# A change to a kernel

A Trainium2 kernel in raw Bass. Each change is traced through the code before it is run; then its result is given, and at the end why.

## The inputs

From the reference program:

~~~python
D_MODEL = 2048
BATCH = 1
SEQ = 256
DEPTH = 1
CHUNK = 64
N_META = 16
ATT_HEADS = 16
ATT_HEAD_DIM = 128
ATT_WIDTH = ATT_HEADS * ATT_HEAD_DIM
CONV_WIDTH = D_MODEL
CONV_GROUPS = 16
CONV_K = 3
Q_BLOCK = 128
EPS = 1e-6
_IN_SIZES = (ATT_WIDTH, ATT_WIDTH, ATT_WIDTH, ATT_HEADS, ATT_WIDTH,
             CONV_WIDTH, CONV_WIDTH, CONV_WIDTH, CONV_WIDTH, D_MODEL, D_MODEL)
N_IN = 4 * ATT_WIDTH + ATT_HEADS + 4 * CONV_WIDTH + 2 * D_MODEL
kernel_name = "fox_shortconv_gated_hybrid_block"
_drawn_inputs = setup_inputs
def setup_inputs(seed: int = 0) -> dict:
    key = jax.random.key(seed)
    ks = jax.random.split(key, 11)
    f32 = jnp.float32
    x = jax.random.normal(ks[0], (BATCH, SEQ, D_MODEL), f32)
    meta_tokens = jax.random.normal(ks[1], (N_META, D_MODEL), f32)
    norm_gain = 1.0 + 0.01 * jax.random.normal(ks[2], (DEPTH, D_MODEL), f32)
    w_in = jax.random.normal(ks[3], (DEPTH, D_MODEL, N_IN), f32) * D_MODEL ** -0.5
    b_f = (jnp.linspace(1.0, 6.0, ATT_HEADS, dtype=f32)[None, :]
           + 0.1 * jax.random.normal(ks[4], (DEPTH, ATT_HEADS), f32))
    conv_w = jax.random.normal(ks[5], (DEPTH, CONV_K, CONV_WIDTH), f32) * CONV_K ** -0.5
    w_att_o = jax.random.normal(ks[6], (DEPTH, ATT_WIDTH, D_MODEL), f32) * ATT_WIDTH ** -0.5
    w_conv_o = jax.random.normal(ks[7], (DEPTH, CONV_WIDTH, D_MODEL), f32) * CONV_WIDTH ** -0.5
    w_out = jax.random.normal(ks[8], (DEPTH, D_MODEL, D_MODEL), f32) * D_MODEL ** -0.5
    final_gain = 1.0 + 0.01 * jax.random.normal(ks[9], (D_MODEL,), f32)
    return {"x": x, "meta_tokens": meta_tokens, "norm_gain": norm_gain, "w_in": w_in,
            "b_f": b_f, "conv_w": conv_w, "w_att_o": w_att_o, "w_conv_o": w_conv_o,
            "w_out": w_out, "final_gain": final_gain}
def setup_inputs(seed=0):
    import zlib
    import numpy as np
    out = dict(_drawn_inputs(seed))
    spreads = {}
    factors = {}
    for name, (base, spread) in spreads.items():
        noise = np.random.default_rng([zlib.crc32(name.encode()), seed]).standard_normal(out[name].shape)
        drawn = base * np.exp(spread * noise) if base else spread * noise
        out[name] = __import__('jax').numpy.asarray(drawn.astype(out[name].dtype))
    for name, factor in factors.items():
        out[name] = (out[name] * factor).astype(out[name].dtype)
    return out
~~~

## The kernel

This version passes the check below. Parts that the changes do not touch are left out, as marked.

~~~python
from contextlib import ExitStack
import concourse.bass as bass
from concourse import mybir
F32 = mybir.dt.float32
F32R = mybir.dt.float32r
ALU = mybir.AluOpType
ACT = mybir.ActivationFunctionType
AX = mybir.AxisListType
P = 128
D = 2048
SEQ = 256
META = 16
TOK = META + SEQ
HEADS = 16
DH = 128
TAPS = 3
EPS = 1e-6
SCALE = DH ** -0.5
NEG = -1e30
KT = D // P
PAIRS = KT // 2
CONV_TOK = SEQ + TAPS - 1
ROW, ROW_PAD = 320, 64
COL_Q, COL_K, COL_V, COL_F = 0, D, 2 * D, 3 * D
COL_Z = COL_F + HEADS
COL_U, COL_GB, COL_GC, COL_ZC = COL_Z + D, COL_Z + 2 * D, COL_Z + 3 * D, COL_Z + 4 * D
COL_MA, COL_MC = COL_Z + 5 * D, COL_Z + 6 * D
UNIT = 1024
RAW, RING, LEAD = 4, 8, 5
UK = 4
PER = KT // UK
N_CONV, N_F, N_ATT, N_OUT = 4 * PER, 2, 3 * PER, 2 * KT
CONV_UNITS = N_CONV * PAIRS
GROUPS, GROUP_COLS = 6, 1024
GROUP_UNITS = (CONV_UNITS - N_CONV) // GROUPS
STEPS = KT // 2
A_AFTER = (0, 1, 2, 3, 4, 5, 6, 7)
B_AFTER = (9, 10, 11, 12, 13, 14, 15, 16)
STEP_AFTER = A_AFTER + B_AFTER
GROUP_SLOTS = GROUP_UNITS + 2 * len(STEP_AFTER)
CONV_RING, QUADS = 5, 3
HOSTED = GROUPS * 2 * len(STEP_AFTER)
F_K, F_LO = 8, 2 * HEADS
N_BRANCH = 2 * KT
U_F = CONV_UNITS + HOSTED
U_WC = U_F + N_F
U_ATT = U_WC + N_BRANCH
U_WA = U_ATT + N_ATT * PAIRS
U_OUT = U_WA + N_BRANCH
UNITS = U_OUT + N_OUT
OUT_STEP = 8
OUT_K = OUT_STEP // 2
HALF = 512
NB = D // HALF
NAT_K = UNIT // HALF
NAT = KT // NAT_K
K0 = META + P
SC = K0 + TOK
TAIL = 2 * META
LAST_Q = slice(4 * P - META, 4 * P)
HI, LO = 0, 1
OUT_BANK = (4, 0)
A, B, C, E = 0, 2, 4, 6
PROJECTIONS = 3
K_OF, Q_OF, V_OF = range(PROJECTIONS)
FREE_A = {"conv": 1, "wc": 1 + 2 * PAIRS, "att": 1 + 2 * PAIRS + NB // 2,
          "wa": 1 + 2 * PAIRS + NB // 2 + PROJECTIONS * PAIRS // 2,
          "out": 1 + 2 * PAIRS + NB + PROJECTIONS * PAIRS // 2}
FREE_B = FREE_A
FREE_C = {"f": 1, "att": 2, "out": 2 + 3 * PAIRS}
FREE_E = {"att": 1, "out": 1 + 2 * PAIRS}
def att_bank(i, which):
    return (A, B)[(PROJECTIONS * i + which) % 2]
def att_free(i, which):
    return FREE_A["att"] + (PROJECTIONS * i + which) // 2
# ... lines 76 to 78 left out
STAGE = {C11: 0, C12: 1, C21: 0, C22: 2}
def conv_slot(n):
    if n < N_CONV:
        return n
    if n >= N_CONV + GROUPS * GROUP_UNITS:
        return U_F + n - CONV_UNITS
    g, r = divmod(n - N_CONV, GROUP_UNITS)
    return N_CONV + GROUP_SLOTS * g + r + 2 * sum(after < r for after in STEP_AFTER)
def step_slot(g, step):
    return conv_slot(N_CONV + g * GROUP_UNITS + STEP_AFTER[step]) + 1
def hi_slot(c):
    return (c - U_F) % CONV_RING if c < U_F else (c + 5) % RING
def lo_slot(c):
    return (hi_slot(c) + 3) % RING
def slot_reused(c):
    return RING + c - (CONV_RING if c < U_F else RING) + 1
def position(n):
    return divmod(n - N_CONV, GROUP_UNITS) if N_CONV <= n else (-1, n)
def group_at(n, offset):
    g, r = divmod(n - N_CONV - offset, GROUP_UNITS)
    return g if r == 0 and 0 <= g < GROUPS else None
def steps_after(n):
    if not N_CONV <= n < N_CONV + GROUPS * GROUP_UNITS:
        return []
    g, r = position(n)
    return [(g, step) for step, after in enumerate(STEP_AFTER) if after == r]
# ... lines 105 to 109 left out
    for step, after in enumerate(STEP_AFTER):
        before = STEP_AFTER[step - 1] if step > 0 else -3
# ... lines 112 to 118 left out
def sums_made(g, step, part):
    per = STEPS + 3 * STEPS
    return g * per + (step + 1 if step < STEPS else STEPS + 3 * (step - STEPS) + part + 1)
def hybrid_block(nc, x, meta_tokens, norm_gain, w_in, b_f, conv_w, w_att_o, w_conv_o, w_out,
# ... lines 123 to 125 left out
    def region(name, size):
        nonlocal base
        at[name] = base
        base += size
        end[name] = base
# ... lines 131 to 138 left out
    def place(reg, name, shape, dtype=F32):
        t = nc.alloc_sbuf_tensor_at(name, shape, dtype, offset=at[reg])
        size = 4
        for s in shape[1:]:
            size *= s
        at[reg] += (size + 31) // 32 * 32
        assert at[reg] <= end[reg], name
        return t
# ... lines 147 to 164 left out
    minus_half = misc("minus_half", [P, 4])
    rstd = misc("rstd", [P, 4])
    nmax = misc("nmax", [P, 2, 2])
    smax = misc("smax", [P, 2, 2])
# ... lines 169 to 201 left out
    gates = nc.dram_tensor("gates_dram", (3, SEQ, D), F32, kind="Internal").ap()
# ... lines 203 to 243 left out
    with ExitStack() as ctx:
        ps = ctx.enter_context(nc.psum_tensor("ps", [P, 8, 512], F32))
        sem = lambda name: ctx.enter_context(nc.semaphore(name))
        x_landed = [[sem(f"x_landed{t}{c}") for c in range(2)] for t in range(2)]
        meta_landed = sem("meta_landed")
        warm = sem("warm")
        rows_landed = sem("rows_landed")
# ... lines 251 to 263 left out
        meta_rstd_turned, meta_gained = sem("meta_rstd_turned"), sem("meta_gained")
        chan_t, chan_done = sem("chan_t"), sem("chan_done")
        meta_turned, meta_scaled = sem("meta_turned"), sem("meta_scaled")
        meta_rounded, meta_split = sem("meta_rounded"), sem("meta_split")
# ... lines 268 to 299 left out
        M_STEP = 4
        GATE_STEP = 6
        CONV_STEPS = 4
        ATT_STEPS = 8
        FIRST_GATE_LOAD, FIRST_GATE_STEP = 5, 8
        Y_PIECES = [(0, slice(0, UNIT)), (0, slice(UNIT, D)),
                    (1, slice(0, UNIT)), (1, slice(UNIT, UNIT + HALF)), (1, slice(UNIT + HALF, D))]
        Y_READY = (2, 4, 6, 7, 8)
        Y_LAST = (1, 4)
        FOLDED = 4
        fold_t, fold_cols = Y_PIECES[FOLDED]
        H_BANKS, META_BANK, HALF_KT = 4, 6, KT // 2
        def y_bank(cols, t):
            return OUT_BANK[cols.start // UNIT] + 2 * t + cols.start % UNIT // HALF
        def half_kt(n):
            return slice(n * HALF_KT, (n + 1) * HALF_KT)
        def h_bank(k):
            return 2 + k % H_BANKS
        def nat_unit(first, nb, j):
            return first + nb * NAT + j
        def nat_bank(nb):
            return (A, B)[nb % 2]
        def quad(g, step):
            return (g * len(STEP_AFTER) + step) % QUADS
        def quad_fill(g, step):
            return ((g * len(STEP_AFTER) + step) // QUADS + 1) * 32
        def group_out(g, part):
            t, half = part // 2, part % 2
            col = g % 2 * GROUP_COLS + half * HALF
            return gates[g // 2, t * P:(t + 1) * P, col:col + HALF]
        def nat_cols(nb):
            return slice(nb * HALF, (nb + 1) * HALF)
        def m_tiles(nb):
            return slice(nb * KT // NB, (nb + 1) * KT // NB)
        def m_bank(nb):
            return A if nb == NB - 1 else C
        def turned_m(nb):
            return ps[:, m_bank(nb):m_bank(nb) + 2, :].rearrange("p b (k n) -> p (b k) n", n=SEQ)
        def z_turned_ps():
            return ps[:, C, :].rearrange("p (b n) -> p b n", n=SEQ)
        def f_weights(c):
            return w_hi[:, hi_slot(c), :].rearrange("p (k n) -> p k n", k=F_K)
        def f_raw(c):
            landed = c - HOSTED
            return w_raw[:, landed % RAW, :].rearrange("p (k n) -> p k n", k=F_K)
        def count(i, per, c):
            return c if i is None else i * per + c
        @block.sync
        def _(sp):
            def load(i, per, c, src, k=UK):
                sp.wait_ge(w_split, count(i, per, c + 1))
                dst = w_raw[:, c % RAW, :].rearrange("p (k n) -> p k n", k=k)
                sp.dma_start(dst, src).then_inc(w_landed[c % RAW], 16)
            def load_stage(first, sources):
                per = PER * len(sources)
                with sp.Fori(1, PAIRS + 1) as i:
                    for j in range(per):
                        w_k, col = sources[j // PER]
                        rows = slice(j % PER * UK, j % PER * UK + UK)
                        load(i, per, first + j - per,
                             w_k[:, rows, bass.ds(i * (2 * P) + (col - 2 * P), 2 * P)])
            def load_natural(first, w_k):
                for nb in range(NB):
                    for j in range(NAT):
                        load(None, 0, nat_unit(first, nb, j),
                             w_k[:, j * NAT_K:(j + 1) * NAT_K, nb * HALF:(nb + 1) * HALF], k=NAT_K)
            def load_conv(n):
                if n >= RAW:
                    sp.wait_ge(w_split, RAW + conv_slot(n - RAW) + 1)
                pair, j = divmod(n, N_CONV)
                col = (COL_U, COL_GC, COL_GB, COL_ZC)[j // PER] + pair * 2 * P
                rows = slice(j % PER * UK, j % PER * UK + UK)
                sp.dma_start(w_raw[:, n % RAW, :].rearrange("p (k n) -> p k n", k=UK),
                             w_in_k[:, rows, col:col + 2 * P]).then_inc(w_landed[n % RAW], 16)
            def load_quad(g, step):
                s = g * len(STEP_AFTER) + step
                if s >= QUADS:
                    before = divmod(s - QUADS, len(STEP_AFTER))
                    sp.wait_ge(w_split, RAW + step_slot(*before) + 2)
                q, k = quad(g, step), 2 * (step % STEPS)
                col = (COL_MC, COL_MA, COL_Z)[g // 2] + g % 2 * GROUP_COLS
                sp.dma_start(quads[:, q, 0, :], w_in_k[:, k, col:col + GROUP_COLS]).then_inc(quad_landed[q], 16)
                width = HALF if step < STEPS else GROUP_COLS
                sp.dma_start(quads[:, q, 1, 0:width], w_in_k[:, k + 1, col:col + width]
                             ).then_inc(quad_landed[q], 16)
# ... lines 385 to 415 left out
        def _(pool):
# ... lines 417 to 432 left out
            for n, (t, rows) in enumerate(((2, META), (0, P), (1, P))):
                pool.wait_ge(var_done, n + 1)
                nc.gpsimd.tensor_tensor(rstd[0:rows, t:t + 1], var[0:rows, t:t + 1], minus_half[0:rows, t:t + 1],
                                        ALU.pow).then_inc(rstd_done, 1)
            pool.wait_ge(consts, 2)
# ... lines 438 to 445 left out
            for t, n in enumerate(Y_LAST):
                pool.wait_ge(y_var, n + 1)
                nc.gpsimd.tensor_tensor(rstd[:, t:t + 1], y_mean[:, n:n + 1], minus_half[:, t:t + 1],
                                        ALU.pow).then_inc(y_rstd, 1)
        @block.scalar
        def _(act):
            def round_unit(i, per, c):
                landed = c - HOSTED if c >= U_F else c
                act.wait_ge(w_landed[c % RAW], count(i, per // RAW * 16, landed // RAW * 16 + 16))
                act.wait_ge(w_used, count(i, per, slot_reused(c)))
                if i is None and U_F <= c < U_F + N_F:
                    nc.scalar.copy(f_weights(c)[:, :, 0:F_LO], f_raw(c)[:, :, 0:F_LO]).then_inc(w_rounded, 1)
                else:
                    nc.scalar.copy(w_hi[:, hi_slot(c), :], w_raw[:, c % RAW, :]).then_inc(w_rounded, 1)
            act.dma_start(meta_nat[:], meta_tokens).then_inc(meta_landed, 16)
            act.dma_start(chan_rows[0:TAPS * KT, :], conv_w.rearrange("t (k p) -> (t k) p", p=P)
                          ).then_inc(rows_landed, 16)
# ... lines 463 to 466 left out
            for t in range(2):
# ... lines 468 to 472 left out
                if t == 0:
                    act.wait_ge(chan_t, 1)
                    nc.scalar.copy(chan[:], ps[:, 0, 0:(TAPS + 1) * KT].rearrange("p (t k) -> p t k", k=KT)
                                   ).then_inc(chan_done, 1)
            act.wait_ge(chan_done, 1)
            act.wait_ge(meta_scaled, 1)
            nc.scalar.copy(h[:, HI, :, 0:META], meta_t[:]).then_inc(meta_rounded, 1)
            round_unit(None, 0, 0)
            def scale_quarter(t, c):
                act.wait_ge(rstd_done, t + 2)
                cols = slice(c * D // 4, (c + 1) * D // 4)
                nc.scalar.activation(x_nat[:, t, cols], x_nat[:, t, cols], ACT.Copy,
                                     scale=rstd[:, t:t + 1]).then_inc(act_normed, 1)
            for k in range(KT):
                act.wait_ge(h_turned, k + 1)
# ... lines 488 to 499 left out
            def round_conv(n):
                c = conv_slot(n)
                act.wait_ge(w_landed[n % RAW], n // RAW * 16 + 16)
                act.wait_ge(w_used, slot_reused(c))
                nc.scalar.copy(w_hi[:, hi_slot(c), :], w_raw[:, n % RAW, :]).then_inc(w_rounded, 1)
# ... lines 505 to 521 left out
            def round_sum(n, src):
                act.wait_ge(s_made, {S1: 1, S3: 2, S2: 3, S4: 4}[n])
                nc.scalar.copy(s_hi[:, n, :, :], src).then_inc(s_rounded, 1)
            def store_gate(g, part, made):
                buffer = stage[STAGE[part]]
                act.wait_ge(made, g + 1)
                act.dma_start(group_out(g, part), buffer[:]).then_inc(gate_stored[part], 16)
# ... lines 529 to 609 left out
            def load_gate(which, name, nb):
                if nb > 0:
                    act.wait_ge(free[nat_bank(nb - 1)], FREE_A[name] + (nb - 1) // 2 + 1)
                else:
                    for part in range(4):
                        act.wait_ge(gate_stored[part], 2 * (which + 1) * 16)
                if nb == 0 and name == "wa":
                    act.wait_ge(pv_done, PAIRS)
                act.dma_start(gate_nat[:], gates[which].rearrange("(t p) n -> p t n", p=P)[:, :, nat_cols(nb)]
                              ).then_inc(gate_landed, 16)
            def make_gate(which, nb):
                act.wait_ge(gate_landed, (which * NB + nb + 1) * 16)
                nc.scalar.activation(gate_nat[:], gate_nat[:], ACT.Sigmoid).then_inc(gate_made, 1)
# ... lines 623 to 663 left out
                        finish_pair(i - 1, j)
                    if j == PER:
                        act.wait_ge(w_used, RING + U_ATT + i * N_ATT + j)
                        bank = att_bank(i, K_OF)
                        nc.scalar.copy(k_hi[:], ps[:, bank:bank + 2, 0:TOK]).then_inc(kq_rounded, 1)
                    if j == 2 * PER:
                        act.wait_ge(free[att_bank(i, Q_OF)], att_free(i, Q_OF) + 1)
                        nc.scalar.copy(q_hi[:], joined[:]).then_inc(kq_rounded, 1)
                    if j == 11:
                        act.wait_ge(att_step, i * ATT_STEPS + 2)
                        for b in range(2):
                            for t, keys in enumerate((slice(0, K0), slice(K0, SC))):
                                last = nc.scalar.activation(probs[:, b, keys], probs[:, b, keys], ACT.Exp,
                                                            bias=nmax[:, b, t:t + 1],
                                                            accum_out=den[:, b, t:t + 1])
                        last.then_inc(exp_done, 1)
                    if j == 3 * PER:
                        act.wait_ge(w_used, RING + U_ATT + i * N_ATT + j)
                        bank = att_bank(i, V_OF)
                        nc.scalar.copy(v_t[:], ps[:, bank:bank + 2, 0:2 * P])
                        nc.scalar.copy(v_tail_t[:], ps[:, bank:bank + 2, META:TOK].rearrange(
                            "p b (t n) -> p b t n", n=P)[:, :, :, P - META:P]).then_inc(free[bank], 1)
            def round_m(nb):
                act.wait_ge(m_turned, nb + 1)
                nc.scalar.copy(m_hi[:, m_tiles(nb), :], turned_m(nb)).then_inc(m_rounded, 1)
            for nb in range(NB):
                for j in range(1, NAT + 1):
                    round_unit(None, 0, nat_unit(U_WA, nb, j) + LEAD)
                    if nb == 0:
                        finish_pair(PAIRS - 1, j)
                    if j == (1 if nb > 0 else FIRST_GATE_LOAD):
                        load_gate(1, "wa", nb)
                    if j == (GATE_STEP if nb > 0 else FIRST_GATE_STEP):
                        make_gate(1, nb)
                    if j == M_STEP and nb > 0:
                        round_m(nb - 1)
            round_m(NB - 1)
            rest = UNITS - (U_OUT + 1 + LEAD)
            with act.Fori(0, rest // RING) as i:
                for j in range(RING):
                    round_unit(i, RING, U_OUT + 1 + LEAD + j)
            for n in range(UNITS - rest % RING, UNITS):
                round_unit(None, 0, n)
            act.wait_ge(x_res_landed, 16)
            nc.scalar.copy(ident_r[:], ident[:]).then_inc(x_rounded, 1)
            nc.scalar.copy(x_hi[:], x_res[:, fold_t, fold_cols]).then_inc(x_rounded, 1)
            for n, (t, cols) in enumerate(Y_PIECES):
                if n == FOLDED:
                    act.wait_ge(y_ready, Y_READY[n])
                    total = ps[:, y_bank(cols, t), :]
                else:
                    act.wait_ge(y_added, n + 1)
                    total = y[:, t, cols]
                nc.scalar.activation(square2[:, t, cols], total, ACT.Square,
                                     accum_out=y_sumsq[:, n:n + 1]).then_inc(y_ss, 1)
                if n in Y_LAST:
                    act.wait_ge(y_rstd, t + 1)
                    for cols in (slice(0, HALF), slice(HALF, UNIT)):
                        nc.scalar.activation(y[:, t, cols], y_gain[:, t, cols], ACT.Copy, scale=rstd[:, t:t + 1]
                                             ).then_inc(y_scaled[0], 1)
                    act.wait_ge(y_scaled[0], 2 * t + 2)
                    last = slice(HALF if t == 0 else 0, UNIT)
                    act.dma_start(out[t * P:(t + 1) * P, last], y[:, t, last]).then_inc(stored, 16)
        @block.vector
        def _(dve):
            def split_unit(i, per, c):
                dve.wait_ge(w_rounded, count(i, per, c + 1))
                if i is None and U_F <= c < U_F + N_F:
                    nc.vector.tensor_tensor(f_weights(c)[:, :, F_LO:F_LO + HEADS], f_raw(c)[:, :, 0:HEADS],
                                            f_weights(c)[:, :, 0:HEADS].bitcast(F32), ALU.subtract
                                            ).then_inc(w_split, 1)
                else:
                    nc.vector.tensor_tensor(w_lo[:, lo_slot(c), :], w_raw[:, c % RAW, :],
                                            w_hi[:, hi_slot(c), :].bitcast(F32), ALU.subtract).then_inc(w_split, 1)
            def join(bank, dst):
                nc.vector.tensor_reduce(dst[:], ps[:, bank:bank + 2, :].rearrange("p b (s n) -> p b n s", n=SEQ),
                                        AX.X, ALU.add).then_inc(free[bank], 1)
            dve.sem_inc(w_split, RAW)
            dve.sem_inc(w_used, RING)
            dve.wait_ge(meta_landed, 16)
            nc.vector.tensor_tensor_reduce(out=square_meta[:], in0=meta_nat[:], in1=meta_nat[:], scale=1.0,
                                           scalar=0.0, op0=ALU.mult, op1=ALU.add,
                                           accum_out=meta_sumsq[:]).then_inc(ss_dve, 1)
            def first_half(t):
                dve.wait_ge(ss_act, 2 * t + 1)
                nc.vector.tensor_scalar(sums[:, t:t + 1], sumsq[:, t, 0:1], 1.0 / D, EPS, ALU.mult,
                                        ALU.add).then_inc(ss_dve, 1)
            def mean_square(t):
                dve.wait_ge(ss_act, 2 * t + 2)
                dve.wait_ge(ss_dve, t + 2)
                nc.vector.scalar_tensor_tensor(out=var[:, t:t + 1], in0=sumsq[:, t, 1:2], scalar=1.0 / D,
                                               in1=sums[:, t:t + 1], op0=ALU.mult, op1=ALU.add).then_inc(var_done, 1)
            def normalise(t, c):
                cols = slice(c * D // 4, (c + 1) * D // 4)
                nc.vector.tensor_scalar(x_nat[:, t, cols], x_nat[:, t, cols], rstd[:, t:t + 1], None, ALU.mult
                                        ).then_inc(normed[t], 1)
            def meta_gains():
                dve.wait_ge(chan_done, 1)
                dve.wait_ge(meta_rstd_turned, 1)
                nc.vector.tensor_tensor(meta_gain[:],
                                        ps[:, META_BANK + 1, P:P + META].unsqueeze(1).to_broadcast([P, KT, META]),
                                        chan[:, TAPS, :].unsqueeze(2).to_broadcast([P, KT, META]),
                                        ALU.mult).then_inc(meta_gained, 1)
            def scale_meta():
                dve.wait_ge(meta_turned, 2)
                dve.wait_ge(meta_gained, 1)
                halves = lambda ap: ap.rearrange("p (n k) m -> p n k m", n=2)
                nc.vector.tensor_tensor(halves(meta_t[:]),
                                        ps[:, META_BANK:META_BANK + 2, 0:P].rearrange("p n (k m) -> p n k m", m=META),
                                        halves(meta_gain[:]), ALU.mult).then_inc(meta_scaled, 1)
            def split_meta():
                dve.wait_ge(meta_rounded, 1)
                nc.vector.tensor_tensor(h[:, LO, :, 0:META], meta_t[:], h[:, HI, :, 0:META].bitcast(F32),
                                        ALU.subtract).then_inc(meta_split, 1)
            dve.wait_ge(ss_dve, 1)
            nc.vector.tensor_scalar(var[0:META, 2:3], meta_sumsq[:], 1.0 / D, EPS, ALU.mult,
                                    ALU.add).then_inc(var_done, 1)
            first_half(0)
            mean_square(0)
            meta_gains()
            dve.wait_ge(rstd_done, 2)
            normalise(0, 0)
            scale_meta()
            first_half(1)
            normalise(0, 1)
            mean_square(1)
            def split_first(c, j, parts):
                dve.wait_ge(w_rounded, c + 1)
                w = slice(j * UNIT // parts, (j + 1) * UNIT // parts)
                nc.vector.tensor_tensor(w_lo[:, lo_slot(c), w], w_raw[:, c, w], w_hi[:, hi_slot(c), w].bitcast(F32),
                                        ALU.subtract
                                        ).then_inc(w_split if j == parts - 1 else w_first, 1)
            def split_h(k):
                dve.wait_ge(h_rounded, k + 1)
                nc.vector.scalar_tensor_tensor(out=h[:, LO, k, META:TOK], in0=ps[:, h_bank(k), 0:SEQ],
                                               scalar=chan[:, TAPS, k:k + 1],
                                               in1=h[:, HI, k, META:TOK].bitcast(F32),
                                               op0=ALU.mult, op1=ALU.subtract).then_inc(h_split, 1)
            dve.wait_ge(rstd_done, 3)
            normalise(1, 0)
            split_meta()
            for k in range(UK):
                split_first(0, k, UK)
                split_h(k)
            split_first(1, 0, 2)
            split_h(UK)
            normalise(1, 2)
            split_h(UK + 1)
            split_first(1, 1, 2)
            split_h(UK + 2)
            split_h(UK + 3)
            normalise(0, 3)
            for k in range(2 * UK, KT):
                if k % UK == 0:
                    split_unit(None, 0, k // UK)
                split_h(k)
            dve.wait_ge(h_split, KT)
            dve.wait_ge(meta_split, 1)
            for bank in (A, B, C, E):
                dve.sem_inc(free[bank], 1)
            for n in range(PER, LEAD + 1):
                split_unit(None, 0, n)
            def split_conv(n):
                c = conv_slot(n)
                dve.wait_ge(w_rounded, c + 1)
                nc.vector.tensor_tensor(w_lo[:, lo_slot(c), :], w_raw[:, n % RAW, :],
                                        w_hi[:, hi_slot(c), :].bitcast(F32), ALU.subtract).then_inc(w_split, 1)
            def add_weights(g, step, part):
                q = quad(g, step)
                b11, b12, b21, b22 = (quads[:, q, k, n * HALF:(n + 1) * HALF] for k in range(2) for n in range(2))
                if part == 0:
                    dve.wait_ge(quad_landed[q], quad_fill(g, step))
                else:
                    dve.wait_ge(t_made, sums_made(g, step, part - 1))
                if step < STEPS:
                    nc.vector.tensor_tensor(b12, b12, b11, ALU.subtract).then_inc(t_made, 1)
                elif part == 0:
                    nc.vector.tensor_tensor(b12, b22, b12, ALU.subtract).then_inc(t_made, 1)
                elif part == 1:
                    nc.vector.tensor_tensor(b11, b12, b11, ALU.add).then_inc(t_made, 1)
                else:
                    nc.vector.tensor_tensor(b21, b11, b21, ALU.subtract).then_inc(t_made, 1)
            def split_step(g, step):
                c, q = step_slot(g, step), quad(g, step)
                dve.wait_ge(w_rounded, c + 1)
                if step < STEPS:
                    nc.vector.tensor_tensor(w_lo[:, lo_slot(c), :].rearrange("p (b n) -> p b n", b=2),
                                            quads[:, q, :, 0:HALF],
                                            w_hi[:, hi_slot(c), :].rearrange("p (b n) -> p b n", b=2).bitcast(F32),
                                            ALU.subtract).then_inc(w_split, 1)
                    dve.wait_ge(w_rounded, c + 2)
                    nc.vector.tensor_tensor(w_lo[:, lo_slot(c + 1), 0:HALF], quads[:, q, 0, HALF:],
                                            w_hi[:, hi_slot(c + 1), 0:HALF].bitcast(F32), ALU.subtract
                                            ).then_inc(w_split, 1)
                else:
                    nc.vector.tensor_tensor(w_lo[:, lo_slot(c), :], quads[:, q, 0, :],
                                            w_hi[:, hi_slot(c), :].bitcast(F32), ALU.subtract).then_inc(w_split, 1)
                    dve.wait_ge(w_rounded, c + 2)
                    nc.vector.tensor_tensor(w_lo[:, lo_slot(c + 1), :], quads[:, q, 1, :],
                                            w_hi[:, hi_slot(c + 1), :].bitcast(F32), ALU.subtract
                                            ).then_inc(w_split, 1)
            def whole_h(dst, t, odd):
                toks = slice(META + t * P, META + (t + 1) * P)
                nc.vector.tensor_tensor(dst, h[:, HI, odd:KT:2, toks].bitcast(F32),
                                        h[:, LO, odd:KT:2, toks].bitcast(F32), ALU.add).then_inc(s_step, 1)
            def split_sum(n, src, rounded):
                dve.wait_ge(s_rounded, rounded)
                nc.vector.tensor_tensor(s_lo[:, n, :, :], src, s_hi[:, n, :, :].bitcast(F32), ALU.subtract
                                        ).then_inc(s_split, 1)
# ... lines 873 to 994 left out
            def gated(first, which, nb, dst):
                dve.wait_ge(w_used, RING + nat_unit(first, nb + 1, 0))
                dve.wait_ge(gate_made, which * NB + nb + 1)
                bank = nat_bank(nb)
                nc.vector.tensor_tensor(dst, ps[:, bank:bank + 2, :], gate_nat[:], ALU.mult).then_inc(free[bank], 1)
# ... lines 1000 to 1087 left out
            def split_m(nb):
                dve.wait_ge(m_rounded, nb + 1)
                nc.vector.tensor_tensor(m_lo[:, m_tiles(nb), :], turned_m(nb), m_hi[:, m_tiles(nb), :].bitcast(F32),
                                        ALU.subtract).then_inc(m_split, 1)
# ... lines 1092 to 1116 left out
            for n, (t, cols) in enumerate(Y_PIECES):
# ... lines 1118 to 1123 left out
                    dve.wait_ge(y_added, n + 1)
                    nc.vector.tensor_tensor(y_gain[:, t, cols], y[:, t, cols], gain_b[:, cols], ALU.mult
                                            ).then_inc(y_gained, 1)
                dve.wait_ge(y_ss, n + 1)
                if n == 0 or n - 1 in Y_LAST:
                    last = nc.vector.tensor_scalar(y_mean[:, n:n + 1], y_sumsq[:, n:n + 1], 1.0 / D, EPS,
                                                   ALU.mult, ALU.add)
                else:
                    dve.wait_ge(y_var, n)
                    last = nc.vector.scalar_tensor_tensor(out=y_mean[:, n:n + 1], in0=y_sumsq[:, n:n + 1],
                                                          scalar=1.0 / D, in1=y_mean[:, n - 1:n],
                                                          op0=ALU.mult, op1=ALU.add)
                last.then_inc(y_var, 1)
                if n in Y_LAST:
                    dve.wait_ge(y_gained, (2, 4)[t])
                    dve.wait_ge(y_rstd, t + 1)
                    for cols in (slice(UNIT, UNIT + HALF), slice(UNIT + HALF, D)):
                        if (t, cols) == (fold_t, fold_cols):
                            last = nc.vector.scalar_tensor_tensor(out=y[:, t, cols], in0=ps[:, bank, :],
                                                                  scalar=rstd[:, t:t + 1], in1=gain_b[:, cols],
                                                                  op0=ALU.mult, op1=ALU.mult)
                        else:
                            last = nc.vector.tensor_scalar(y[:, t, cols], y_gain[:, t, cols], rstd[:, t:t + 1], None,
                                                           ALU.mult)
                        last.then_inc(y_scaled[1], 1)
        @block.tensor
        def _(pe):
            def project(i, per, c, bank, src, part, kt0, blocks=2, k_in=UK,
                        before=None, after=None, pieces=None):
                if not pieces:
                    pe.wait_ge(w_split, count(i, per, RAW + c + 1))
                width = UNIT // k_in
                cols = part.stop - part.start
                for kk in range(k_in):
                    k = kt0 + kk
                    if pieces and kk in pieces:
                        pe.wait_ge(*pieces[kk])
                    if before:
                        before(k)
                    for b in range(blocks):
                        w = slice(kk * width + b * P, kk * width + (b + 1) * P)
                        hi, lo = w_hi[:, hi_slot(c), w], w_lo[:, lo_slot(c), w]
                        if cols == SEQ:
                            last = wide_product(halves(bank + b), hi, lo, src[:, :, k, part],
                                                start=(k == 0), stop=(k == KT - 1))
                        else:
                            last = product(ps[:, bank + b, 0:cols], hi, lo, src[:, HI, k, part],
                                           src[:, LO, k, part], start=(k == 0), stop=(k == KT - 1))
                        if kk == k_in - 1 and b == blocks - 1:
                            last.then_inc(w_used, 1)
                    if after:
                        after(k)
            def natural(first, name, nb, gated_before):
                bank = nat_bank(nb)
                pe.wait_ge(free[bank], FREE_A[name] + nb // 2)
                for j in range(NAT):
                    c = nat_unit(first, nb, j)
                    if nb == 0:
                        pe.wait_ge(o_split, gated_before + j + 1)
                    pe.wait_ge(w_split, RAW + c + 1)
                    for kk in range(NAT_K):
                        k = j * NAT_K + kk
                        w_cols = slice(kk * HALF, (kk + 1) * HALF)
                        for t in range(2):
                            toks = slice(t * P, (t + 1) * P)
                            last = product(ps[:, bank + t, :], o[:, HI, k, toks], o[:, LO, k, toks],
                                           w_hi[:, hi_slot(c), w_cols], w_lo[:, lo_slot(c), w_cols],
                                           start=(k == 0), stop=(k == KT - 1))
                    last.then_inc(w_used, 1)
                    if name == "wa" and nb == 0:
                        finish_pair(PAIRS - 1, j)
                    if name == "wa" and j == 1 and nb > 0:
                        turn_m(nb - 1)
            def turn_m(nb):
                pe.wait_ge(merged_made, nb + 1)
                if nb > 0:
                    pe.wait_ge(m_split, nb)
                if nb == NB - 1:
                    pe.wait_ge(free[A], FREE_A["out"])
                for ct in range(KT // NB):
                    for t in range(2):
                        last = nc.tensor.transpose(turned_m(nb)[:, ct, t * P:(t + 1) * P],
                                                   merged[:, t, ct * P:(ct + 1) * P], ident[:])
                last.then_inc(m_turned, 1)
            def product(dst, a_hi, a_lo, b_hi, b_lo, start=True, stop=True, resumed=False):
                nc.tensor.matmul(dst, a_hi, b_hi, start=start, stop=False, skip_group_check=resumed)
                nc.tensor.matmul(dst, a_hi, b_lo, start=False, stop=False, skip_group_check=resumed)
                return nc.tensor.matmul(dst, a_lo, b_hi, start=False, stop=stop, skip_group_check=resumed)
            def halves(bank):
                return ps[:, bank, :].rearrange("p (s n) -> p s n", n=SEQ)
            def tails(ap):
                return ap.rearrange("p (t n) -> p t n", n=P)[:, :, P - META:P]
            def wide_product(dst, a_hi, a_lo, b, start=True, stop=True):
                nc.tensor.matmul(dst, a_hi, b, start=start, stop=False)
                return nc.tensor.matmul(dst[:, HI, :], a_lo, b[:, HI, :], start=False, stop=stop)
            ALL, REAL, CONV = slice(0, TOK), slice(META, TOK), slice(META - TAPS + 1, TOK)
            def keep_busy(n):
                for _ in range(n):
                    nc.tensor.transpose(ps[:, 1, 0:P], ident[:], ident[:])
            pe.wait_ge(consts, 1)
            keep_busy(16)
            AHEAD = 4
            ON_SCALAR = {(1, 4): 1, (0, 8): 2, (1, 12): 3}
            ON_VECTOR = {(0, 0): 1, (0, 4): 2, (0, 12): 3, (1, 0): 1, (1, 8): 2}
            def turn(k):
                if k >= H_BANKS:
                    pe.wait_ge(h_split, k - H_BANKS + 1)
                for t in range(2):
                    last = turn_half(k, t)
                last.then_inc(h_turned, 1)
            def turn_half(k, t):
                if (t, k) in ON_SCALAR:
                    pe.wait_ge(act_normed, ON_SCALAR[t, k])
                elif (t, k) in ON_VECTOR:
                    pe.wait_ge(normed[t], ON_VECTOR[t, k])
                return nc.tensor.transpose(ps[:, h_bank(k), t * P:(t + 1) * P], x_nat[:, t, k * P:(k + 1) * P],
                                           ident[:])
            def turn_meta(n):
                for k in range(n * HALF_KT, (n + 1) * HALF_KT):
                    last = nc.tensor.transpose(ps[:, META_BANK + n, k % HALF_KT * META:(k % HALF_KT + 1) * META],
                                               meta_nat[:, k * P:(k + 1) * P], ident[0:META, 0:META])
                last.then_inc(meta_turned, 1)
            def conv_unit(n):
                pair, j = divmod(n, N_CONV)
                bank = (A, B)[j // PER % 2]
                if j % PER == 0:
                    pe.wait_ge(free[bank], FREE_A["conv"] + 2 * pair + j // (2 * PER))
                part = CONV if j < 2 * PER else REAL
                project(None, 0, conv_slot(n), bank, h, part, j % PER * UK)
            def h_piece(t, k):
                toks = slice(META + t * P, META + (t + 1) * P)
                return h[:, HI, k, toks], h[:, LO, k, toks]
            def sum_piece(n, s):
                return s_hi[:, n, s, :], s_lo[:, n, s, :]
            def strassen_step(g, step):
                c, s = step_slot(g, step), step % STEPS
                first, last_one = s == 0, s == STEPS - 1
                left, right = slice(0, HALF), slice(HALF, UNIT)
                one = lambda cols: (w_hi[:, hi_slot(c), cols], w_lo[:, lo_slot(c), cols])
                two = lambda cols: (w_hi[:, hi_slot(c + 1), cols], w_lo[:, lo_slot(c + 1), cols])
                p1, p2, p5_, p7 = (ps[:, bank, :] for bank in (P1_BANK, P2_BANK, P5_BANK, P7_BANK))
                if step < STEPS:
                    if first:
                        pe.wait_ge(s_split, 1)
                        if g > 0:
                            pe.wait_ge(c21_made, g)
                    pe.wait_ge(w_split, RAW + c + 1)
                    product(p1, *h_piece(0, 2 * s), *one(left), start=first, stop=last_one)
                    product(p2, *h_piece(0, 2 * s + 1), *one(right), start=first, stop=last_one).then_inc(w_used, 1)
                    pe.wait_ge(w_split, RAW + c + 2)
                    product(p5_, *sum_piece(S1, s), *two(left), start=first, stop=last_one).then_inc(w_used, 1)
                else:
                    if first:
                        pe.wait_ge(s_split, 4)
                        pe.wait_ge(c11_made, g + 1)
                        pe.wait_ge(p5_kept, g + 1)
                    pe.wait_ge(w_split, RAW + c + 1)
                    product(p1, *sum_piece(S2, s), *one(left), start=False, stop=last_one, resumed=True)
                    product(p7, *sum_piece(S3, s), *one(right), start=first, stop=last_one).then_inc(w_used, 1)
                    pe.wait_ge(w_split, RAW + c + 2)
                    product(p2, *h_piece(1, 2 * s + 1), *two(left), start=first, stop=last_one)
                    product(p5_, *sum_piece(S4, s), *two(right), start=False, stop=last_one, resumed=True
                            ).then_inc(w_used, 1)
            pe.wait_ge(meta_landed, 16)
            turn_meta(0)
            turn_meta(1)
            pe.wait_ge(rows_landed, 32)
            rows = (TAPS + 1) * KT
            nc.tensor.transpose(ps[:, 0, 0:rows], chan_rows[:], ident[0:rows, 0:rows]).then_inc(chan_t, 1)
            keep_busy(6)
            pe.wait_ge(rstd_done, 1)
            nc.tensor.transpose(ps[:, META_BANK + 1, P:P + META], rstd[0:META, 2:3].to_broadcast([META, P]),
                                ident[0:META, 0:META]).then_inc(meta_rstd_turned, 1)
            keep_busy(6)
            for k in range(AHEAD):
                turn_half(k, 0)
            keep_busy(14)
            for k in range(AHEAD):
                turn_half(k, 1).then_inc(h_turned, 1)
            pe.wait_ge(chan_done, 1)
            keep_busy(6)
            for j in range(PER):
                def before(k):
                    pe.wait_ge(h_split, k + 1)
                    pe.wait_ge(meta_split, 1)
                def after(k):
                    if k + AHEAD < KT:
                        turn(k + AHEAD)
                whole = (w_split, RAW + j + 1)
                pieces = ({0: (w_first, 1), 1: (w_first, 2), 2: (w_first, 3), 3: whole},
                          {0: (w_first, UK), 2: whole}, None, None)[j]
                project(None, 0, conv_slot(j), A, h, CONV, j * UK, before=before, after=after, pieces=pieces)
            for n in range(PER, CONV_UNITS):
                conv_unit(n)
                for g, step in steps_after(n):
                    strassen_step(g, step)
            pe.wait_ge(c21_made, GROUPS)
            pe.wait_ge(free[C], FREE_C["f"])
            for j in range(N_F):
                c = U_F + j
                pe.wait_ge(w_split, RAW + c + 1)
                for kk in range(F_K):
                    k = j * F_K + kk
                    def f_high(k):
                        return nc.tensor.matmul(ps[0:F_LO + HEADS, C, 0:TOK], f_weights(c)[:, kk, 0:F_LO + HEADS],
                                                h[:, HI, k, ALL], start=(k == 0), stop=(k == KT - 1))
                    def f_low_h(k):
                        return nc.tensor.matmul(ps[0:HEADS, C, 0:TOK], f_weights(c)[:, kk, 0:HEADS],
                                                h[:, LO, k, ALL], start=False, stop=False)
                    if k == 0:
                        f_high(k)
                        last = f_low_h(k)
                    else:
                        f_low_h(k)
                        last = f_high(k)
                last.then_inc(w_used, 1)
            for nb in range(NB):
                natural(U_WC, "wc", nb, 0)
            def finish_pair(i, j):
                if j == 0:
                    pe.wait_ge(free[att_bank(i, V_OF)], att_free(i, V_OF) + 1)
                    pe.wait_ge(free[E], FREE_E["att"] + 2 * i)
                    for b in range(2):
                        for t in range(2):
                            toks = slice(t * P, (t + 1) * P)
                            nc.tensor.transpose(ps[:, E + b, toks], v_t[:, b, toks], ident[:])
                        last = nc.tensor.transpose(ps[0:TAIL, E + b, 2 * P:3 * P], v_tail_t[:, b, :, :], ident[:])
                    last.then_inc(v_turned, 1)
                if j == 1:
                    pe.wait_ge(att_step, i * ATT_STEPS + 5)
                    pe.wait_ge(free[C], FREE_C["att"] + 3 * i + 1)
                    for b in range(2):
                        nc.tensor.transpose(ps[:, C + b, 0:P], probs[:, b, 0:P], ident[:])
                        nc.tensor.transpose(ps[:, C + b, P:2 * P], probs[:, b, K0:K0 + P], ident[:])
                        nc.tensor.transpose(ps[:, C + b, 2 * P:3 * P], probs[:, b, K0 + P:K0 + 2 * P], ident[:])
                        last = nc.tensor.transpose(ps[0:TAIL, C + b, 3 * P:4 * P], probs_tail[:, b, :, :], ident[:])
                    last.then_inc(p_turned, 1)
                if j == 3:
                    pe.wait_ge(z_landed, (i + 1) * 16)
                    pe.wait_ge(free[C], FREE_C["att"] + 3 * i + 2)
                    for b in range(2):
                        for t in range(2):
                            last = nc.tensor.transpose(z_turned_ps()[:, b, t * P:(t + 1) * P],
                                                       z_nat[:, t, b * P:(b + 1) * P], ident[:])
                    last.then_inc(z_turned, 1)
                    pe.wait_ge(free[E], FREE_E["att"] + 2 * i + 1)
                    for b in range(2):
                        o_t = halves(E + b)
                        wide_product(o_t, v_hi[:, b, 0:P], v_lo[:, b, 0:P], probs_t[:, :, b, 0:2 * P], stop=False)
                        wide_product(o_t[:, :, P:2 * P], v_hi[:, b, P:2 * P], v_lo[:, b, P:2 * P],
                                     probs_t[:, :, b, 2 * P:3 * P], start=False, stop=False)
                        last = nc.tensor.matmul(tails(o_t[:, HI, :]), v_tail[:, b, :], p_tail[:, b, :, :],
                                                start=False, stop=True)
                    last.then_inc(pv_done, 1)
            for i in range(PAIRS):
                for j in range(N_ATT):
                    which = j // PER
                    bank = att_bank(i, which)
                    if j % PER == 0:
                        pe.wait_ge(free[bank], att_free(i, which))
                    project(None, 0, U_ATT + i * N_ATT + j, bank, h, REAL if which == Q_OF else ALL, j % PER * UK)
                    if i > 0:
                        finish_pair(i - 1, j)
                    if j == 9:
                        pe.wait_ge(q_split, i + 1)
                        pe.wait_ge(free[C], FREE_C["att"] + 3 * i)
                        for b in range(2):
                            for qs, keys, dst in ((slice(0, P), slice(0, K0), slice(0, K0)),
                                                  (slice(P, 2 * P), slice(0, TOK), slice(K0, SC))):
                                last = product(ps[:, C + b, dst], q_hi[:, b, qs], q_lo[:, b, qs],
                                               k_hi[:, b, keys], k_lo[:, b, keys])
                        last.then_inc(s_done, 1)
            for nb in range(NB):
                natural(U_WA, "wa", nb, PAIRS)
            def out_product(u, t, q):
                k, c = u // OUT_STEP * OUT_K + u % OUT_K, u // OUT_K % 2
                toks, w, slot = slice(t * P, (t + 1) * P), slice(q * HALF, (q + 1) * HALF), U_OUT + u
                last = product(ps[:, OUT_BANK[c] + 2 * t + q, :], m_hi[:, k, toks], m_lo[:, k, toks],
                               w_hi[:, hi_slot(slot), w], w_lo[:, lo_slot(slot), w], start=(k == 0),
                               stop=(k == KT - 1))
                if k == KT - 1:
                    last.then_inc(y_ready, 1)
                return last
# ... lines 1407 to 1429 left out
            for piece in (x_hi, x_lo):
                nc.tensor.matmul(ps[:, y_bank(fold_cols, fold_t), :], ident_r[:], piece[:], start=False, stop=False)
            for q in range(2):
                for u in last_units[OUT_K:]:
                    out_product(u, 1, q)
_INS = ["x", "meta_tokens", "norm_gain", "w_in", "b_f", "conv_w", "w_att_o", "w_conv_o", "w_out", "final_gain"]
def kernel(**inputs):
# ... lines 1437 to 1441 left out
    for name in _INS:
# ... lines 1443 to 1446 left out
        args.append(nc.dram_tensor(f"in_{name}", a.shape, mybir.dt.from_np(a.dtype), kind="ExternalInput").ap())
    neg_c_dram = nc.dram_tensor("neg_c_dram", (HEADS, TOK), F32, kind="Internal").ap()
    out = nc.dram_tensor("out", (SEQ, D), F32, kind="ExternalOutput").ap()
# ... lines 1450 to 1453 left out
~~~

## The check

Each version is built for the chip and then run in the instruction-level simulator with its race detector on. The run must end, and the outputs must be finite and agree with the reference within bounds. A version can fail by a data race, a semaphore race, a deadlock, NaN or inf, wrong values, a read of memory that it has not written, or a refusal by the build. The simulator fills memory that was never written with NaN and refuses most reads of bytes that still belong to an earlier tile. The race detector takes semaphore waits and drains, with what follows from them, as order. Queue order serves between TensorE's matmuls and transposes, except in the row-tile case below; on another engine it does not order a compute instruction's write after an earlier compute instruction's read, whatever the distance. It also counts as data races, when nothing orders them, two engines on one PSUM bank and 32-partition quadrant, reads included; two matmuls from different row tiles of one tiling mode into one bank and quadrant; and two Pool instructions in which different Q7 cores both read or both write the same 16 partitions, the cores being counted from each operand's start partition. A wait on an engine's compute instruction covers its earlier compute instructions. Most reads of SBUF or PSUM bytes last written under another tensor's name are refused, padding included.

## Change 1, to the kernel above

~~~diff
--- before.py
+++ after.py
@@ -1221,7 +1221,7 @@
                 for _ in range(n):
                     nc.tensor.transpose(ps[:, 1, 0:P], ident[:], ident[:])
             pe.wait_ge(consts, 1)
-            keep_busy(16)
+            keep_busy(30)
             AHEAD = 4
             ON_SCALAR = {(1, 4): 1, (0, 8): 2, (1, 12): 3}
             ON_VECTOR = {(0, 0): 1, (0, 4): 2, (0, 12): 3, (1, 0): 1, (1, 8): 2}
@@ -1284,24 +1284,24 @@
                     product(p2, *h_piece(1, 2 * s + 1), *two(left), start=first, stop=last_one)
                     product(p5_, *sum_piece(S4, s), *two(right), start=False, stop=last_one, resumed=True
                             ).then_inc(w_used, 1)
-            pe.wait_ge(meta_landed, 16)
-            turn_meta(0)
-            turn_meta(1)
             pe.wait_ge(rows_landed, 32)
             rows = (TAPS + 1) * KT
             nc.tensor.transpose(ps[:, 0, 0:rows], chan_rows[:], ident[0:rows, 0:rows]).then_inc(chan_t, 1)
-            keep_busy(6)
+            keep_busy(2)
             pe.wait_ge(rstd_done, 1)
             nc.tensor.transpose(ps[:, META_BANK + 1, P:P + META], rstd[0:META, 2:3].to_broadcast([META, P]),
                                 ident[0:META, 0:META]).then_inc(meta_rstd_turned, 1)
-            keep_busy(6)
+            pe.wait_ge(meta_landed, 16)
+            turn_meta(0)
+            keep_busy(4)
+            turn_meta(1)
             for k in range(AHEAD):
                 turn_half(k, 0)
-            keep_busy(14)
+            keep_busy(12)
             for k in range(AHEAD):
                 turn_half(k, 1).then_inc(h_turned, 1)
             pe.wait_ge(chan_done, 1)
-            keep_busy(6)
+            keep_busy(5)
             for j in range(PER):
                 def before(k):
                     pe.wait_ge(h_split, k + 1)
~~~

### Trace

1. The hunks in order.
   - `keep_busy(16)` becomes `keep_busy(30)`: PE transposes into bank 1, columns 0:128.
   - The block `pe.wait_ge(meta_landed, 16)`, `turn_meta(0)`, `turn_meta(1)` leaves its place ahead of the `rows_landed` wait. It touches banks 6 and 7, `meta_nat` and `meta_turned`.
   - `keep_busy(6)` after `chan_t` becomes 2.
   - The `meta_rstd_turned` transpose stays after `rstd_done`, writing bank 7, columns 128:144. The meta block now follows it, with `keep_busy(4)` between its halves.
   - `keep_busy(14)` becomes 12, and the last `keep_busy(6)` becomes 5.

2. The `keep_busy` counts. Each call writes `ps[:, 1, 0:P]` from `ident`, after `pe.wait_ge(consts, 1)`. In this phase the other engines' PSUM accesses are `chan` in bank 0 (ACT), bank 7 (`meta_gains`), banks 6 and 7 (`scale_meta`), and banks 2 to 5 (`h_bank`). The first projection, into bank A = 0 and 1, is also PE work. No count carries a semaphore, so the changed numbers close.

3. Does the new PE order deadlock? PE waits `rows_landed` 32, posts `chan_t`, then waits `rstd_done` 1. That comes from Pool after `var_done` 1, which DVE posts after `ss_dve` 1, itself from the meta reduction after `meta_landed` 16. None of the printed waits in that chain needs `meta_turned` or `meta_rstd_turned`. PE then posts `meta_rstd_turned` 1 and `meta_turned` 1 and 2. `turn_half(0, 0)` waits `normed[0]` 1, which DVE posts after `meta_gains` and before `scale_meta`. `scale_meta` waits `meta_turned` 2, already posted by then. No cycle appears.

4. Are the operands present? `turn_meta` still follows its `meta_landed` wait, and `ident` is covered by `consts`. The rstd transpose reads `rstd[0:META, 2:3]`; Pool's first loop trip is `(2, META)`, writing exactly that column before `rstd_done` 1. Its operands are unchanged.

5. Bytes of bank 7. `turn_meta(1)` runs k = 8 to 15 and writes columns `k % 8 * 16` onward: 0:16 for k = 8, 64:80 for k = 12, 112:128 for k = 15. The rstd transpose writes 128:144. The bytes are disjoint, and both writers are TensorE, whose matmuls complete in program order. Neither accumulates, so the reversed write order does not damage either value.

6. Who reads bank 7 between those writes? `meta_gains` does `dve.wait_ge(chan_done, 1)`, `dve.wait_ge(meta_rstd_turned, 1)`, then reads `ps[:, META_BANK + 1, P:P + META]`: bank 7, all 128 partitions. Before the change, both `turn_meta` calls preceded the transpose carrying `meta_rstd_turned`, so that wait covered every PE write to bank 7. After it, the wait covers only the rstd transpose. `turn_meta(1)` is issued later, behind `turn_meta(0)` and four dummy transposes.

7. Does anything else hold DVE back until `turn_meta(1)` ends? Its earlier waits are `meta_landed`, `ss_dve`, `ss_act` 1 and 2, then `chan_done` 1. `chan_done` follows `chan_t`, issued before the rstd transpose. The `ss_act` lines are left out; nothing printed ties them to `meta_turned`. The `meta_turned` 2 wait sits in `scale_meta`, after `meta_gains` and `normalise(0, 0)`. So DVE is not held.

8. Does PE wait for DVE instead? Between `meta_rstd_turned` and the end of `turn_meta(1)` the only wait is `meta_landed` 16. `meta_gained` is awaited by DVE, not here by PE. The first PE wait following from `meta_gains` is `normed[0]` 1 in `turn_half(0, 0)`, after `turn_meta(1)`. The two accesses are therefore unordered in both directions.

9. Do disjoint columns excuse it? The Trainium skill's PSUM page says a collision goes by bank and 32-partition quadrant, whatever the addresses, and that the hardware does not arbitrate. The DVE read of columns 128:144 and the PE writes to 0:128 share bank 7 in all four quadrants. The check counts that pair as a data race.

10. Remaining place: `scale_meta` reads banks 6 and 7 after `meta_turned` 2, posted by the last transpose of `turn_meta(1)`, which also covers the rstd transpose. That closes. The values would still be computed correctly where the timings miss each other, so wrong values rank below the missing order. The forecast is a PSUM bank conflict between `turn_meta(1)` and the read in `meta_gains`, present on every schedule as an unordered pair.

Verdict before the run: it fails with a data race (chance of passing: 4 in 100).

### Result

The version failed with a data race.

~~~text
PsumBankConflict: PSUM bank conflict (core 0): DVE READ(ps) and the earlier PE WRITE(ps) both use PSUM bank 7, partitions 0-31, and nothing orders them: the earlier instruction is PE instruction #54 and engine DVE is only synchronized with PE instructions through #34.
Prior Instruction I-5519 :  PE Matmult out=[dt.float32@ps_set+3696:[[4096, 128], [1, 16]]] in=[dt.float32@ident_49_set:[[128, 16], [1, 16]], dt.float32@meta_nat_76_set+1920:[[2048, 16], [1, 128]]] start_tensor_calc=True stop_tensor_calc=True is_transpose=True tile_size=(32, 128) tile_position=(0, 0)  update:S[meta_turned]++1
Current Instruction I-3241 : DVE TensorTensor wait:S[meta_rstd_turned]>=1 out=[dt.float32@meta_gain_80_set:[[256, 128], [1, 256]]] in=[dt.float32@ps_set+3712:[[4096, 128], [0, 16], [1, 16]], dt.float32@chan_51_set+48:[[64, 128], [1, 16], [0, 16]]] op=AluOpType.mult  update:S[meta_gained]++1
~~~

## Trying a fix

Steps 6 to 9 found it: #54 is `turn_meta(1)`'s k = 15 transpose (3696 - 3584 = column 112), #34 the rstd transpose; the current `meta_gains` read starts at 3712, column 128. That read must also wait for `meta_turned` 2, which keeps the new PE order and needs no other bank.

~~~diff
--- before.py
+++ after.py
@@ -761,4 +761,5 @@
                 dve.wait_ge(chan_done, 1)
                 dve.wait_ge(meta_rstd_turned, 1)
+                dve.wait_ge(meta_turned, 2)
                 nc.vector.tensor_tensor(meta_gain[:],
                                         ps[:, META_BANK + 1, P:P + META].unsqueeze(1).to_broadcast([P, KT, META]),
~~~

`meta_turned` 2 comes from the k = 15 transpose, so it covers every earlier PE write to bank 7. The new risk is a deadlock, but between #34 and #54 PE waits only for `meta_landed` 16, and its wait for `normed[0]` 1 comes later. `scale_meta` already waits for this count. What remains is a left-out line that relied on `chan_t` or `meta_rstd_turned` also covering the meta transposes; that seems unlikely. Chance of passing: 94 in 100.

The patched version passed the check.

The pass confirms that DVE's bank 7 read is now ordered after `turn_meta(1)`, without a deadlock; the patched version was not run on a chip. The patch cures the fault and keeps the new PE order, but gives up any overlap of `meta_gains` with the meta transposes. "That read must also wait" is too strong: issuing `turn_meta(1)` before the rstd transpose would also serve, at the cost of part of the change.

## Why change 1 failed

The check counts two engines' accesses by PSUM bank and 32-partition quadrant, and a semaphore wait on an engine's compute instruction covers that instruction and the engine's earlier compute instructions, never later ones. In the original order `turn_meta(1)` preceded the signalling transpose, so the same wait covered it.

A chip is exposed too: the Trainium skill's PSUM page says a TensorE write and a VectorE read on one bank and quadrant at once raise an error and can return wrong data. An actual overlap on a chip is not run.

The trace in hindsight. Right cause. Step 6 decided it, and steps 7 to 9 excluded other orders and disjoint columns as an excuse. Step 7 rested partly on left-out `ss_act` lines; the message settles that doubt, since it puts DVE's order with PE short of the write. The patched version also bears out step 3 on the PE side: with the added wait for `meta_turned` 2, no cycle appears.

To carry over. When a PE instruction carrying a semaphore is moved ahead of other PE writes, check which later writes its wait no longer covers, and compare them with the waiter's PSUM accesses, reads and writes alike, by bank and quadrant, not by column.
